# A change to a kernel

A Trainium2 kernel in Tile for eight cores. Each change is traced through the code before it is run; then its result is given, and at the end why.

## The inputs

From the reference program:

~~~python
D_MODEL = 1024
BATCH = 1
SEQ = 512
DEPTH = 1
N_META = 16
N_ATTN_HEADS = 16
QK_NOPE_DIM = 64
QK_ROPE_DIM = 32
QK_HEAD_DIM = QK_NOPE_DIM + QK_ROPE_DIM
V_HEAD_DIM = 64
Q_LORA_RANK = 384
KV_LORA_RANK = 256
ROPE_THETA = 10000.0
ATTN_WIDTH = N_ATTN_HEADS * V_HEAD_DIM
Q_BLOCK = 128
SSD_EXPAND = 2
SSD_WIDTH = SSD_EXPAND * D_MODEL
SSD_HEAD_DIM = 64
N_SSD_HEADS = SSD_WIDTH // SSD_HEAD_DIM
N_SSD_GROUPS = 4
D_STATE = 128
CONV_WIDTH = 5
CONV_DIM = SSD_WIDTH + 2 * N_SSD_GROUPS * D_STATE
CHUNK = 128
N_BRANCHES = 2
NORM_EPS = 1e-6
IN_SPLITS = (Q_LORA_RANK, KV_LORA_RANK, QK_ROPE_DIM, ATTN_WIDTH, SSD_WIDTH, CONV_DIM, 2 * N_SSD_HEADS, N_BRANCHES * D_MODEL)
IN_DIM = Q_LORA_RANK + KV_LORA_RANK + QK_ROPE_DIM + ATTN_WIDTH + SSD_WIDTH + CONV_DIM + 2 * N_SSD_HEADS + N_BRANCHES * D_MODEL
kernel_name = "hybrid_mla_ssd_meta_encoder"
_drawn_inputs = setup_float32
def setup_float32(seed: int = 0) -> dict:
    key = jax.random.key(0)
    ks = jax.random.split(key, 20)
    f32 = jnp.float32
    nrm = lambda k, shape, s: jax.random.normal(k, shape, f32) * s
    gain = lambda k, shape: 1.0 + 0.02 * jax.random.normal(k, shape, f32)
    u = jax.random.uniform(ks[10], (DEPTH, 2, N_SSD_HEADS), f32)
    dt0 = jnp.exp(u * (math.log(0.1) - math.log(0.001)) + math.log(0.001))
    dt_bias = dt0 + jnp.log(-jnp.expm1(-dt0))
    a_log = jnp.log(jax.random.uniform(ks[11], (DEPTH, 2, N_SSD_HEADS), f32, 1.0, 16.0))
    return {
        "x": jax.random.normal(ks[0], (BATCH, SEQ, D_MODEL), f32),
        "meta_tokens": nrm(ks[1], (N_META, D_MODEL), 1.0),
        "norm_w": gain(ks[2], (DEPTH, D_MODEL)),
        "w_in": nrm(ks[3], (DEPTH, D_MODEL, IN_DIM), D_MODEL ** -0.5),
        "q_norm_w": gain(ks[4], (DEPTH, Q_LORA_RANK)),
        "w_uq": nrm(ks[5], (DEPTH, Q_LORA_RANK, N_ATTN_HEADS * QK_HEAD_DIM), Q_LORA_RANK ** -0.5),
        "kv_norm_w": gain(ks[6], (DEPTH, KV_LORA_RANK)),
        "w_ukv": nrm(ks[7], (DEPTH, KV_LORA_RANK, N_ATTN_HEADS * (QK_NOPE_DIM + V_HEAD_DIM)), KV_LORA_RANK ** -0.5),
        "w_attn_proj": nrm(ks[8], (DEPTH, ATTN_WIDTH, D_MODEL), ATTN_WIDTH ** -0.5),
        "conv_w": nrm(ks[9], (DEPTH, CONV_WIDTH, CONV_DIM), CONV_WIDTH ** -0.5),
        "conv_b": nrm(ks[12], (DEPTH, CONV_DIM), 0.02),
        "dt_bias": dt_bias,
        "a_log": a_log,
        "d_skip": 1.0 + 0.1 * jax.random.normal(ks[13], (DEPTH, N_SSD_HEADS), f32),
        "ssd_norm_w": gain(ks[14], (DEPTH, SSD_WIDTH)),
        "w_ssd_proj": nrm(ks[15], (DEPTH, SSD_WIDTH, D_MODEL), SSD_WIDTH ** -0.5),
        "w_out": nrm(ks[16], (DEPTH, D_MODEL, D_MODEL), D_MODEL ** -0.5),
        "final_norm_w": gain(ks[17], (D_MODEL,)),
    }
def setup_float32(seed=0):
    import zlib
    import numpy as np
    out = dict(_drawn_inputs(seed))
    spreads = {}
    factors = {'meta_tokens': 3.518,
     'norm_w': 3.812,
     'q_norm_w': 8.0,
     'kv_norm_w': 8.0,
     'conv_b': 30.056,
     'ssd_norm_w': 46.888,
     'final_norm_w': 8.258,
     'd_skip': 8.0}
    for name, (base, spread) in spreads.items():
        noise = np.random.default_rng([zlib.crc32(name.encode()), seed]).standard_normal(out[name].shape)
        drawn = base * np.exp(spread * noise) if base else spread * noise
        out[name] = __import__('jax').numpy.asarray(drawn.astype(out[name].dtype))
    for name, factor in factors.items():
        out[name] = (out[name] * factor).astype(out[name].dtype)
    return out
def setup_inputs():
    return {k: jnp.asarray(v).astype(jnp.bfloat16) for k, v in setup_float32(0).items()}
~~~

## The kernel

This version passes the check below. Parts that the changes do not touch are left out, as marked.

~~~python
from contextlib import ExitStack
import numpy as np
import ml_dtypes
from concourse import mybir
import concourse.bass as bass
BF = mybir.dt.bfloat16
F32 = mybir.dt.float32
AF = mybir.ActivationFunctionType
OP = mybir.AluOpType
AX = mybir.AxisListType
ALL = ("core_a", "core_b", "hbm")
GROUPS = [list(range(8))]
EPS = 1e-6
def input_shard_spec():
    return {
        "x": (None, ALL, None),
        "w_uq": (None, None, ALL),
        "w_ukv": (None, None, ALL),
        "a_log": (None, None, ALL),
        "d_skip": (None, ALL),
        "ssd_norm_w": (None, ALL),
    }
# ... lines 23 to 34 left out
    cc = np.concatenate([cos, cos], 1)
# ... lines 36 to 43 left out
def kernel(tc, ins, outs):
# ... lines 45 to 54 left out
    with tc.sbuf_pool(name="sb", bufs=1) as sb, tc.sbuf_pool(name="work", bufs=3) as wk, \
            tc.psum_pool(name="ps", bufs=8) as pp, tc.manual_schedule(), ExitStack() as stack:
        n = [0]
        def st(shape, dt=BF, name=None):
            n[0] += 1
            return sb.tile(shape, dt, name=name or f"t{n[0]}")
        def bank(name="bank"):
            return pp.tile([128, 512], F32, name=name, tag="bank")
        dma = nc.sync.dma_start
        V, S, P, T = nc.vector, nc.scalar, nc.gpsimd, nc.tensor
        def dep(a, b, kind="NoSync"):
            tc.add_manual_dep(a.ins, b.ins.name, mybir.DependencyInfo(
                getattr(mybir.DependencyClass, kind), mybir.DependencyReason.DATA), reason="order")
        xo = st([80, 1024], name="xo")
        ones = st([128, 128], name="ones")
        V.memset(ones[:], 1.0)
        st4 = st([128, 16], F32, name="st4")
        S.preload_act_table_set("exp_and_others")
        sd = nc.scalar.dma_start
        tri = st([128, 5, 128], name="tri")
        ident = tri[:, 0, :]
        T1 = [tri[:, 1, :], tri[:, 3, :]]
        T2 = [tri[:, 2, :], tri[:, 4, :]]
        rowsv = st([8, 128], name="rowsv")
        rows2 = st([2, 128], name="rows2")
# ... lines 80 to 85 left out
        wl = sb.tile([128, 8, 736], BF, name="wl", tag="wl")
        dma(out=wl[:, :, 0:288], in_=wv[:, :, 384:672])
        sd(out=alog[:], in_=ins["a_log"][0].unsqueeze(0).broadcast_to([128, 2, 4]))
        sd(out=dtb[:], in_=ins["dt_bias"][0].rearrange("a b -> (a b)").unsqueeze(0).broadcast_to([80, 64]))
        dma(out=wl[:, :, 288:352], in_=wv[:, :, 6816:6880])
        pid = nc.sync.partition_id()
        grp = pid // 2
        wBC = sb.tile([128, 8, 2, 128], BF, name="wBC", tag="t1")
        wX = sb.tile([128, 8, 256], BF, name="wX", tag="t3")
        wZ = sb.tile([128, 8, 384], BF, name="wZ", tag="t5")
        wM = sb.tile([128, 8, 256], BF, name="wM", tag="t4")
# ... lines 97 to 99 left out
        dma(out=ropek[:], in_=ropek_d[bass.ds(pid * 80, 80), :])
        dma(out=nrw[:, 384:640], in_=ins["kv_norm_w"][0:1, :].broadcast_to([80, 256]))
        dsk = st([128, 4], name="dsk")
        sel = st([64, 2, 4], name="sel")
# ... lines 104 to 108 left out
        ropeq = st([64, 2, 512], name="ropeq")
        wA = st([128, 8, 1024], name="wA")
        wS = st([128, 16, 1024], name="wS")
        wO = st([128, 8, 1024], name="wO")
# ... lines 113 to 118 left out
        def more_loads(gate_on):
            first = dma(out=wl[:, :, 352:736], in_=wv[:, :, 0:384])
            dep(first, gate_on, "Sync")
            dma(out=nrw[:, 0:384], in_=ins["q_norm_w"][0:1, :].broadcast_to([80, 384]))
            dma(out=wZ[:, :, 0:256], in_=wv[:, :, bass.ds(pid * 256 + 1696, 256)])
            dma(out=wZ[:, :, 256:384], in_=wv[:, :, bass.ds(pid * 128 + 672, 128)])
            dma(out=sel[:], in_=sel_d[:, :, bass.ds(pid * 4, 4)])
            dma(out=dsk[:], in_=ins["d_skip"][0:1, :].broadcast_to([128, 4]))
            dma(out=cwr[1:6, 0:256], in_=cw[:, bass.ds(pid * 256, 256)])
            dma(out=cwr[1:6, 256:512].rearrange("t (b c) -> t b c", b=2),
# ... lines 129 to 136 left out
        def proj_loads(gate_on):
            first = dma(out=wBC[:, :, 0, :], in_=wv[:, :, bass.ds(grp * 128 + 5792, 128)])
            dep(first, gate_on, "Sync")
            dma(out=wBC[:, :, 1, :], in_=wv[:, :, bass.ds(grp * 128 + 6304, 128)])
            dma(out=wM[:], in_=wv[:, :, bass.ds(pid * 256 + 6880, 256)])
        def late_loads():
            for h in range(2):
                dma(out=xres[64 * h:64 * h + 64, :], in_=x[:, 512 * h:512 * h + 512])
                dma(out=fw[64 * h:64 * h + 64, :],
                    in_=ins["final_norm_w"][512 * h:512 * h + 512].unsqueeze(0).broadcast_to([64, 512]))
            dma(out=pair[:], in_=pair_d[:])
            late = []
            for dst, src, n_ in ((wS, wSv, 16), (wA, wAv, 8), (wO, wOv, 8)):
                for k in range(n_):
                    dd = dma(out=dst[:, k, :], in_=src[:, k, :])
# ... lines 152 to 162 left out
        def warm(cnt, cols=512):
            if not cnt:
                return
            b = bank("warm_ps")
            for _ in range(cnt):
                T.matmul(b[:, 0:cols], lhsT=ones[:], rhs=wd[:, 0:cols], start=True, stop=True)
        def rstd(dst, src, psum=False):
            r_, n_ = dst.shape[0], dst.shape[1]
            if psum:
                V.tensor_scalar(out=dst, in0=src, scalar1=EPS, scalar2=None, op0=OP.add)
            else:
                P.tensor_tensor(out=dst, in0=src, in1=epst[0:r_, 0:n_], op=OP.add)
            P.tensor_tensor(out=dst, in0=dst, in1=mhalf[0:r_, 0:n_], op=OP.pow)
        def hv(ap):
            return ap.rearrange("p (h q) -> p h q", h=4)
        def bc(ap, m=128):
            return ap.unsqueeze(2).broadcast_to([m, 4, 64])
        uT = st([128, 8, 528], name="uT")
        latT = st([128, 6, 8, 64], name="latT")
        grx = st([128, 8, 2, 64], name="grx")
        yrx = st([128, 8, 3, 64], name="yrx")
        orx = st([128, 8, 64], name="orx")
        cc = stack.enter_context(tc.collective(
            replica_groups=GROUPS, shared_outs=[uT[:], latT[:], grx[:], yrx[:], orx[:]], sems=6))
        slots = list(cc.sems)
        def send(dst, src, pat_kind, pat):
            sem = slots.pop(0)
            inc = cc.remote_dma_broadcast_einops(dst, src, remote_sem=sem, **{pat_kind: pat})
            cc.wait_inc(sem, inc, acquire=[dst])
        sqs = wk.tile([128, 1024], BF, name="sqs", bufs=1)
        S.activation(sqs[0:80, :], xo[:], AF.Square, scale=1.0 / 32, accum_out=st4[0:80, 0:1])
        rstd(st4[0:80, 1:2], st4[0:80, 0:1])
        ea = st([128, 2, 4], F32, name="ea")
        S.activation(ea[:], alog[:], AF.Exp)
        S.preload_act_table_set("softplus")
        warm(9)
        rows_ps = bank("rows_ps")
        T.matmul(rows_ps[:, 0:8], lhsT=rowsv[:], rhs=ident[0:8, 0:8], start=True, stop=True)
        vec = st([128, 8], F32, name="vec")
        V.tensor_copy(out=vec[:], in_=rows_ps[:, 0:8])
        dg = st([80, 80], name="dg")
        V.tensor_scalar(out=dg[:], in0=ident[0:80, 0:80], scalar1=st4[0:80, 1:2], scalar2=None, op0=OP.mult)
        uo = st([128, 8, 80], name="uo")
        for half in range(2):
# ... lines 207 to 210 left out
            uo_ev = V.tensor_tensor(out=uo[:, 4 * half:4 * half + 4, :], in0=bv,
                            in1=vec[:, 4 * half:4 * half + 4].unsqueeze(2).broadcast_to([128, 4, 80]), op=OP.mult)
            send(uT[:, 4 * half:4 * half + 4, 16:528].rearrange("p k (r t) -> p k r t", r=8),
                 uo[:, 4 * half:4 * half + 4, 0:64], "repeat", "R p k t -> S p k R t")
        more_loads(uo_ev)
        def ux(k):
            return uT[:, k, 16:528]
        def lx(k, c=None):
            v = latT[:, k].rearrange("p r f -> p (r f)")
            return v if c is None else v[:, 128 * c:128 * c + 128]
        pad = {}
        for nm in ("x0", "x1", "B", "C"):
# ... lines 223 to 233 left out
        P.memset(dt[:], 0.0)
        P.tensor_copy(out=uT[:, :, 0:16], in_=uo[:, :, 64:80])
        def in_proj(*pairs):
            bb = [(pad[nm], w, bank("in_ps"), bank("in_ps")) for nm, w in pairs]
            for kh in range(2):
                for pt, w, b, m in bb:
                    for k in range(4 * kh, 4 * kh + 4):
                        T.matmul(b[:, 0:264], lhsT=w[:, k, :], rhs=uT[:, k, 0:264], start=(k == 0), stop=(k == 7))
                        T.matmul(m[:, 0:264], lhsT=w[:, k, :], rhs=uT[:, k, 264:528], start=(k == 0), stop=(k == 7))
            for pt, w, b, m in bb:
                V.tensor_copy(out=pt[:, 2:266], in_=b[:, 0:264])
                V.tensor_copy(out=pt[:, 266:530], in_=m[:, 0:264])
# ... lines 246 to 253 left out
        dtl = st([80, 64], name="dtl")
        V.tensor_tensor(out=dtr[:], in0=kps[0:80, 288:352], in1=dtb[:], op=OP.add)
        S.activation(sqs[0:80, 0:256], kps[0:80, 0:256], AF.Square, scale=1.0 / 16, accum_out=st4[0:80, 4:5])
        S.activation(dtl[:], dtr[:], AF.Softplus)
        S.preload_act_table_set("silu_and_others")
        V.tensor_tensor(out=kr1[:], in0=kps[0:80, 256:288], in1=ropek[:, 0:32], op=OP.mult)
        V.tensor_tensor(out=kr2[:, 0:16], in0=kps[0:80, 272:288], in1=ropek[:, 32:48], op=OP.mult)
        V.tensor_tensor(out=kr2[:, 16:32], in0=kps[0:80, 256:272], in1=ropek[:, 48:64], op=OP.mult)
        V.tensor_tensor(out=kpe[:], in0=kr1[:], in1=kr2[:], op=OP.add)
        rstd(st4[0:80, 5:6], st4[0:80, 4:5])
        V.scalar_tensor_tensor(out=lat[:, 384:640], in0=kps[0:80, 0:256], scalar=st4[0:80, 5:6], in1=nrw[:, 384:640], op0=OP.mult, op1=OP.mult)
# ... lines 265 to 272 left out
        V.tensor_copy(out=lo[0:96, 5, :], in_=lv[0:96, 5, :])
        V.tensor_copy(out=lo[:, 3:5, :], in_=lv[:, 3:5, :])
        qps = bank("q_ps")
        for k in range(8):
            T.matmul(qps[0:80, 0:384], lhsT=uo[:, k, :], rhs=wl[:, k, 352:736], start=(k == 0), stop=(k == 7))
        S.activation(sqs[0:80, 0:384], qps[0:80, 0:384], AF.Square, scale=384.0 ** -0.5, accum_out=st4[0:80, 2:3])
        rstd(st4[0:80, 3:4], st4[0:80, 2:3])
        V.scalar_tensor_tensor(out=lat[:, 0:384], in0=qps[0:80, 0:384], scalar=st4[0:80, 3:4], in1=nrw[:, 0:384], op0=OP.mult, op1=OP.mult)
        diag = sb.tile([128, 20, 128], BF, name="diag", tag="t6")
        cvec = st([128, 26], F32, name="cvec")
        def mk_diag(j):
            for k in range(5):
                V.tensor_scalar(out=diag[:, 5 * j + k, :], in0=ident, scalar1=cvec[:, 6 * j + k + 1:6 * j + k + 2], scalar2=None, op0=OP.mult)
        zf = st([128, 3, 512], name="zf")
        def zproj(j):
            b = bank("z_ps")
            for k in range(8):
                T.matmul(b[:], lhsT=wZ[:, k, j * 128:(j + 1) * 128], rhs=ux(k), start=(k == 0), stop=(k == 7))
            S.activation(zf[:, j, :], b[:], AF.Silu)
        zproj(0)
        lps = bank("lat_ps")
# ... lines 294 to 296 left out
        lo_ev = V.tensor_copy(out=lo[:, 0:3, :], in_=lv)
        send(latT[:], lo[:, :, 0:64], "repeat", "R p k t -> S p k R t")
        proj_loads(lo_ev)
        late_loads()
# ... lines 301 to 305 left out
        V.tensor_copy(out=cvec[:], in_=cv_ps[:, 0:26])
# ... lines 307 to 309 left out
        for c in range(4):
            T.matmul(dp[:, c * 8:c * 8 + 8], lhsT=latT[0:64, 5, 2 * c:2 * c + 2, :].rearrange("p r f -> p (r f)"), rhs=selv, start=True, stop=True)
        T.matmul(dp[0:16, 32:40], lhsT=lo[0:64, 5, 64:80], rhs=selv, start=True, stop=True)
        V.tensor_copy(out=dt[:, :, 1:5, :], in_=dp[:, 0:32].rearrange("p (c d h) -> p d c h", c=4, d=2))
        V.tensor_copy(out=dt[0:16, :, 0, :], in_=dp[0:16, 32:40].rearrange("p (d h) -> p d h", d=2))
# ... lines 315 to 318 left out
        P.tensor_copy(out=wnp[:], in_=wuq[:, :, :, 0:64])
        P.tensor_copy(out=wpe[:, :, 0:2, :], in_=wuq[:, :, :, 64:96])
        P.tensor_copy(out=wpe[:, :, 2:4, 0:16], in_=wuq[:, :, :, 80:96])
        P.tensor_copy(out=wpe[:, :, 2:4, 16:32], in_=wuq[:, :, :, 64:80])
        P.tensor_copy(out=wkn[:], in_=wukv[:, :, :, 0:64])
        P.tensor_copy(out=wvv[:], in_=wukv[:, :, :, 64:128])
# ... lines 325 to 328 left out
        for d in range(2):
            V.scalar_tensor_tensor(out=dA[:, d], in0=dt[:, d], scalar=-1.0,
                                   in1=ea[:, d].unsqueeze(1).broadcast_to([128, 5, 4]), op0=OP.mult, op1=OP.mult)
        dAb = st([128, 2, 5, 4], name="dAb")
        V.tensor_copy(out=dAb[:], in_=dA[:])
        dskv = st([128, 2], F32, name="dskv")
        dskd = st([128, 2, 128], name="dskd")
        for a in range(2):
            P.tensor_copy(out=dskv[64 * a:64 * a + 64, :], in_=dsk[64 * a:64 * a + 64, :].rearrange("p (t a) -> p a t", a=2)[:, a, :])
        for t in range(2):
            P.tensor_scalar(out=dskd[:, t, :], in0=ident, scalar1=dskv[:, t:t + 1], scalar2=0.0, op0=OP.mult, op1=OP.add)
        ta = st([128, 2, 4, 4, 128], name="ta")
        for c in range(1, 5):
            for d in range(2):
                P.tensor_tensor(out=ta[:, d, c - 1], in0=T1[d].unsqueeze(1).broadcast_to([128, 4, 128]),
                                in1=dAb[:, d, c, :].unsqueeze(2).broadcast_to([128, 4, 128]), op=OP.mult)
        Bf = st([128, 528], name="Bf")
        Cf = st([128, 512], name="Cf")
        Bt = st([128, 5, 128], name="Bt")
        def conv_f(nm, dst, j):
            b = bank("cv_ps")
            for k in range(5):
                T.matmul(b[:], lhsT=diag[:, 5 * j + k, :], rhs=pad[nm][:, 16 + k:528 + k], start=(k == 0), stop=(k == 4))
            S.activation(dst, b[:], AF.Silu, bias=cvec[:, 6 * j:6 * j + 1])
        def conv_all(nm, dst, j):
            bb = [bank("cv_ps"), bank("cv_ps")]
            for k in range(5):
                for a in range(2):
                    T.matmul(bb[a][:, 0:264], lhsT=diag[:, 5 * j + k, :], rhs=pad[nm][:, 264 * a + k:264 * a + k + 264], start=(k == 0), stop=(k == 4))
            for a in range(2):
                S.activation(dst[:, 264 * a:264 * a + 264], bb[a][:, 0:264], AF.Silu, bias=cvec[:, 6 * j:6 * j + 1])
        def b_tok():
            b = bank("bt_ps")
            for c in range(4):
                T.matmul(b[:, c * 128:(c + 1) * 128], lhsT=Bf[:, 16 + c * 128:16 + (c + 1) * 128], rhs=ident, start=True, stop=True)
            V.tensor_copy(out=Bt[:, 1:5, :].rearrange("p a b -> p (a b)"), in_=b[:])
        xt = st([128, 5, 256], name="xt")
        xf = st([128, 2, 528], name="xf")
        def x_tok(t):
            b = bank("xt_ps")
            for c in range(4):
                T.matmul(b[:, c * 128:(c + 1) * 128], lhsT=xf[:, t, 16 + c * 128:16 + (c + 1) * 128], rhs=ident, start=True, stop=True)
            o_, i_ = xt[:, 1:5, t * 128:(t + 1) * 128], b[:].rearrange("p (c f) -> p c f", c=4)
            if t == 0:
                V.tensor_copy(out=o_, in_=i_)
            else:
                S.activation(o_, i_, AF.Copy)
        def meta_tok():
            b = bank("mt_ps")
            for i in range(3):
                T.matmul(b[0:16, i * 128:(i + 1) * 128], lhsT=(xf[:, i, 0:16] if i < 2 else Bf[:, 0:16]), rhs=ident, start=True, stop=True)
            V.tensor_copy(out=xt[0:16, 0, :], in_=b[0:16, 0:256])
            V.tensor_copy(out=Bt[0:16, 0, :], in_=b[0:16, 256:384])
        def qkv():
            kx, km = bank("kx_ps"), bank("km_ps")
# ... lines 384 to 386 left out
            for h in range(2):
                S.activation(kT[0:64, h, 0:512], kx[64 * h:64 * h + 64, :], AF.Copy)
                V.tensor_copy(out=kT[0:64, h, 512:528], in_=km[64 * h:64 * h + 64, 0:16])
            qn, qp = bank("qn_ps"), bank("qp_ps")
# ... lines 391 to 394 left out
            r1 = wk.tile([64, 512], BF, name="r1", bufs=1)
            r2 = wk.tile([64, 512], BF, name="r2", bufs=1)
            V.tensor_tensor(out=r1[:], in0=qp[0:64, :], in1=ropeq[:, 0, :], op=OP.mult)
            V.tensor_tensor(out=r2[:], in0=qp[64:128, :], in1=ropeq[:, 1, :], op=OP.mult)
            S.activation(qT[0:64, 0, :], qn[0:64, :], AF.Copy)
            S.activation(qT[0:64, 1, :], qn[64:128, :], AF.Copy)
            for h in range(2):
                V.tensor_tensor(out=qT[64:96, h, :], in0=r1[32 * h:32 * h + 32, :], in1=r2[32 * h:32 * h + 32, :], op=OP.add)
        def vproj():
            vb, vm = bank("v_ps"), bank("vm_ps")
            for c in range(4):
                for k in range(2):
                    T.matmul(vb[:, c * 128:(c + 1) * 128], lhsT=lx(3 + k, c), rhs=wvv[:, k].rearrange("p a b -> p (a b)"),
                             start=(k == 0), stop=(k == 1))
            for k in range(2):
                T.matmul(vm[0:16, 0:128], lhsT=lo[:, 3 + k, 64:80], rhs=wvv[:, k].rearrange("p a b -> p (a b)"), start=(k == 0), stop=(k == 1))
            for h in range(2):
                S.activation(Va[:, 0:4, h, 0:64], vb[:].rearrange("p (c h q) -> p c h q", c=4, h=2)[:, :, h, :], AF.Copy)
            V.tensor_copy(out=Va[0:16, 4, :, 0:64], in_=vm[0:16, 0:128].rearrange("p (h q) -> p h q", h=2))
        mx = st([128, 2, 4, 2], F32, name="mx")
        nmx = st([128, 2, 4], name="nmx")
        def smax(h):
            smb = bank("sm_ps")
            for c in range(4):
                b = bank("s_ps")
                T.matmul(b[:], lhsT=qT[0:96, h, c * 128:(c + 1) * 128], rhs=kT[0:96, h, 0:512], start=True, stop=True)
                T.matmul(smb[:, c * 16:c * 16 + 16], lhsT=qT[0:96, h, c * 128:(c + 1) * 128], rhs=kT[0:96, h, 512:528], start=True, stop=True)
                V.tensor_reduce(out=mx[:, h, c, 0:1], in_=b[:], axis=AX.X, op=OP.max)
            V.tensor_reduce(out=mx[:, h, :, 1:2], in_=smb[:, 0:64].rearrange("p (c f) -> p c f", c=4), axis=AX.X, op=OP.max)
            m2 = wk.tile([128, 4], F32, name="m2")
            V.tensor_tensor(out=m2[:].unsqueeze(2), in0=mx[:, h, :, 0:1], in1=mx[:, h, :, 1:2], op=OP.max)
            V.tensor_scalar(out=nmx[:, h, :], in0=m2[:], scalar1=-1.0, scalar2=None, op0=OP.mult)
        def mrow(h):
            mb = bank("mrow_ps")
            for c in range(4):
                T.matmul(mb[96:97, c * 128:(c + 1) * 128], lhsT=nmx[:, h, c:c + 1], rhs=ident, start=True, stop=True)
            S.activation(qT[96:97, h, :], mb[96:97, :], AF.Copy)
        PT = sb.tile([128, 5, 2, 512], BF, name="PT", tag="wl")
        expf = S.activation
        def st_exp(h, c):
            M = 128 if c < 4 else 16
            b = bank("st_ps")
            T.matmul(b[0:M, :], lhsT=kT[0:97, h, c * 128:c * 128 + M], rhs=qT[0:97, h, :], start=True, stop=True)
            expf(PT[0:M, c, h, :], b[0:M, :], AF.Exp, scale=96.0 ** -0.5)
        obk = {}
        pss = sb.tile([128, 2, 512], BF, name="pss", tag="t1")
        a2o = st([128, 8, 64], name="a2o")
        def psum_p(E, t, a=None):
            E.tensor_tensor(out=pss[:], in0=PT[:, t], in1=(pss[:] if a is None else PT[:, a]), op=OP.add)
        def pv(t, first=False, last=False):
            if first:
                obk[0] = bank("o_ps")
            M = 128 if t < 4 else 16
            for h in range(2):
                T.matmul(obk[0][64 * h:64 * h + 64, :], lhsT=Va[0:M, t, h, :], rhs=PT[0:M, t, h, :], start=first, stop=last)
        def pl(src, M, first=False, last=False):
            if first:
                obk[1] = bank("l_ps")
            for h in range(2):
                T.matmul(obk[1][64 * h:64 * h + 64, :], lhsT=ones[0:M, 0:64], rhs=src[0:M, h], start=first, stop=last)
        def attn_out():
            rl = sb.tile([128, 512], F32, name="rl", tag="t2")
            V.reciprocal(out=rl[:], in_=obk[1][:])
            V.tensor_tensor(out=rl[:], in0=rl[:], in1=zf[:, 2, :], op=OP.mult)
            V.tensor_tensor(out=a2o[:].rearrange("p s f -> p (s f)"), in0=obk[0][:], in1=rl[:], op=OP.mult)
            send(orx[:], a2o[:], "rearrange", "R p S f -> S p R f")
        a2g = st([128, 8, 2, 64], name="a2g")
        def gates():
            for t in range(2):
                b = bank("m_ps")
                for k in range(8):
                    T.matmul(b[:], lhsT=wM[:, k, t * 128:(t + 1) * 128], rhs=ux(k), start=(k == 0), stop=(k == 7))
                expf(a2g[:, :, t, :], b[:].rearrange("p (s f) -> p s f", s=8), AF.Tanh, scale=0.5)
        fac = st([128, 80], F32, name="fac")
        wfac = st([128, 28], F32, name="wfac")
        so = 48
        def factors():
            eb = bank("ex_ps")
            for o, w_, l_, d, c0, c1 in ((0, 16, T1[0], 0, 0, 4), (16, 12, T1[1], 1, 2, 5), (28, 12, ones[:], 0, 1, 4),
                                         (40, 8, ones[:], 1, 2, 4), (48, 16, T2[0], 0, 1, 5), (64, 16, T2[1], 1, 1, 5)):
                T.matmul(eb[:, o:o + w_], lhsT=l_, rhs=dAb[:, d, c0:c1, :], start=True, stop=True)
            expf(fac[:], eb[:, 0:80], AF.Exp)
            for o, w_, d, c0, c1 in ((0, 16, 0, 0, 4), (16, 12, 1, 2, 5)):
                V.tensor_tensor(out=wfac[:, o:o + w_].rearrange("p (c h) -> p c h", h=4),
                                in0=fac[:, o:o + w_].rearrange("p (c h) -> p c h", h=4), in1=dt[:, d, c0:c1, :], op=OP.mult)
        Gm = st([128, 2, 4, 128], name="Gm")
        def gmat():
            gb = bank("g_ps")
            for c in range(4):
                T.matmul(gb[:, c * 128:(c + 1) * 128], lhsT=Bf[:, 16 + c * 128:16 + (c + 1) * 128], rhs=Cf[:, c * 128:(c + 1) * 128], start=True, stop=True)
            for d in range(2):
                V.tensor_tensor(out=Gm[:, d], in0=gb[:].rearrange("p (c l) -> p c l", c=4),
                                in1=T2[d].unsqueeze(1).broadcast_to([128, 4, 128]), op=OP.mult)
        xdt = sb.tile([128, 2, 5, 256], BF, name="xdt", tag="t5")
        def xdt_c(c):
            for d in range(2):
                P.tensor_tensor(out=hv(xdt[:, d, c, :]), in0=hv(xt[:, c, :]), in1=bc(dt[:, d, c, :]), op=OP.mult)
        Hin = sb.tile([128, 2, 5, 256], BF, name="Hin", tag="t6")
        xwa = sb.tile([128, 8, 256], BF, name="xwa", tag="t1")
        xwb = sb.tile([128, 8, 256], BF, name="xwb", tag="t3")
        xws = {}
        def weigh(d, E):
            for s_ in (range(0, 4) if d == 0 else (4, 3, 2)):
                M = 16 if s_ == 0 else 128
                col = 4 * s_ if d == 0 else 16 + 4 * (s_ - 2)
                xw = (xwa if d == 0 else xwb)[:, s_, :]
                E.tensor_tensor(out=hv(xw[0:M, :]), in0=hv(xt[0:M, s_, :]), in1=bc(wfac[0:M, col:col + 4], M), op=OP.mult)
                xws[(d, s_)] = xw
        def state(d, c):
            s_ = c - 1 if d == 0 else c + 1
            M = 16 if s_ == 0 else 128
            hb = bank("h_ps")
            T.matmul(hb[:, 0:256], lhsT=Bt[0:M, s_, :], rhs=xws[(d, s_)][0:M], start=True, stop=True)
            if s_ == (0 if d == 0 else 4):
                S.activation(Hin[:, d, c, :], hb[:, 0:256], AF.Copy)
            else:
                col = 28 + 4 * (s_ - 1) if d == 0 else 40 + 4 * (s_ - 2)
                ht = wk.tile([128, 256], F32, name="ht", bufs=1)
                V.tensor_tensor(out=hv(ht[:]), in0=hv(Hin[:, d, s_, :]), in1=bc(fac[:, col:col + 4]), op=OP.mult)
                V.tensor_tensor(out=Hin[:, d, c, :], in0=ht[:], in1=hb[:, 0:256], op=OP.add)
        mms = {}
        def seg(c):
            sg = bank("seg_ps")
            for h in range(4):
                for d in range(2):
                    T.matmul(sg[:, h * 128:(h + 1) * 128], lhsT=ta[:, d, c - 1, h, :], rhs=T2[d], start=(d == 0), stop=(d == 1))
            ee = wk.tile([128, 4, 128], BF, name="ee", bufs=2)
            expf(ee[:].rearrange("p a b -> p (a b)"), sg[:], AF.Exp)
            for d in range(2):
                mm = wk.tile([128, 4, 128], BF, name="mm", bufs=6)
                V.tensor_tensor(out=mm[:], in0=ee[:], in1=Gm[:, d, c - 1, :].unsqueeze(1).broadcast_to([128, 4, 128]), op=OP.mult)
                mms[(c, d)] = mm
        ysf = st([128, 2, 512], name="ysf")
        yq = st([128, 2, 512], name="yq")
        a2y = st([128, 8, 3, 64], name="a2y")
        yo_t = {}
        def yoff(c):
            tts = yo_t[c] = []
            for d in ([0, 1] if c < 4 else [0]):
                fb = bank("yo_ps")
                T.matmul(fb[:, 0:256], lhsT=Cf[:, (c - 1) * 128:c * 128], rhs=Hin[:, d, c, :], start=True, stop=True)
                tt = wk.tile([128, 256], BF, name="tt", bufs=4)
                V.tensor_tensor(out=hv(tt[:]), in0=hv(fb[:, 0:256]), in1=bc(fac[:, so + 16 * d + 4 * (c - 1):so + 16 * d + 4 * c]), op=OP.mult)
                tts.append(tt)
        def ychunk(c):
            tts = yo_t[c]
            yb = bank("y_ps")
            cs = slice((c - 1) * 128, c * 128)
            for t in range(2):
                r_ = yb[:, t * 128:(t + 1) * 128]
                for i, tt in enumerate(tts):
                    T.matmul(r_, lhsT=tt[:, t * 128:(t + 1) * 128], rhs=ident, start=(i == 0), stop=False)
                for d in range(2):
                    for a in range(2):
                        h = 2 * t + a
                        T.matmul(r_[64 * a:64 * a + 64], lhsT=xdt[:, d, c, h * 64:h * 64 + 64], rhs=mms[(c, d)][:, h, :], start=False, stop=False)
                T.matmul(r_, lhsT=dskd[:, t, :], rhs=xf[:, t, 16 + (c - 1) * 128:16 + c * 128], start=False, stop=True)
            V.tensor_tensor(out=ysf[:, :, cs], in0=yb[:, 0:256].rearrange("p (t l) -> p t l", t=2), in1=zf[:, 0:2, cs], op=OP.mult)
            if c < 4:
                P.tensor_tensor(out=yq[:, :, cs], in0=ysf[:, :, cs], in1=ysf[:, :, cs], op=OP.mult)
            else:
                S.activation(yq[:, :, cs], ysf[:, :, cs], AF.Square)
            for t in range(2):
                V.tensor_scalar(out=a2y[:, 2 * c - 2:2 * c, t, :], in0=ysf[:, t, cs].rearrange("p (s f) -> p s f", s=2),
                                scalar1=cvec[:, 24 + t:25 + t], scalar2=None, op0=OP.mult)
        def yout():
            sb_ = bank("ssq_ps")
            for cs in (slice(0, 384), slice(384, 512)):
                for t in range(2):
                    T.matmul(sb_[:, cs], lhsT=ones[:], rhs=yq[:, t, cs], start=(t == 0), stop=(t == 1))
            S.activation(a2y[:, :, 2, :], sb_[:].rearrange("p (s f) -> p s f", s=8), AF.Copy)
            send(yrx[:], a2y[:], "rearrange", "R p S a f -> S p R a f")
        gate = sb.tile([128, 2, 512], BF, name="gate", tag="t4")
        def gate_in(br):
            b = bank("gt_ps")
            for h in range(2):
                for r in range(2):
                    for t in range(2):
                        T.matmul(b[64 * h:64 * h + 64, r * 256 + t * 128:r * 256 + t * 128 + 128],
                                 lhsT=grx[:, br * 4 + h * 2 + r, t, :], rhs=ident, start=True, stop=True)
            S.activation(gate[:, br, :], b[:], AF.Identity, bias=1.0)
        qkv()
        mk_diag(0)
        in_proj(("B", wBC[:, :, 0, :]))
        mk_diag(1)
        smax(0)
        in_proj(("C", wBC[:, :, 1, :]))
        mk_diag(2)
        mk_diag(3)
        smax(1)
        conv_all("x0", xf[:, 0, :], 0)
        conv_all("x1", xf[:, 1, :], 1)
        conv_all("B", Bf[:], 2)
        conv_f("C", Cf[:], 3)
        x_tok(0)
        x_tok(1)
        b_tok()
        meta_tok()
        mrow(0)
        mrow(1)
        factors()
        gmat()
        weigh(1, P)
        weigh(0, V)
        for c in range(1, 5):
            xdt_c(c)
        vproj()
        gates()
        state(0, 1)
        state(1, 3)
        seg(1)
        state(0, 2)
        state(1, 2)
        state(0, 3)
        state(1, 1)
        state(0, 4)
        send(grx[:], a2g[:], "rearrange", "R p S a f -> S p R a f")
        exps = [4, 0, 1, 2]
        for c in range(1, 5):
            yoff(c)
            if c < 4:
                seg(c + 1)
            for h in range(2):
                st_exp(h, exps[c - 1])
            if c in (2, 3):
                gate_in(c - 2)
            if c == 4:
                pv(4, first=True)
                pv(0)
                pl(PT[:, 4], 16, first=True)
            ychunk(c)
            if c == 3:
                psum_p(P, 0, 1)
        st_exp(0, 3)
        st_exp(1, 3)
        yout()
        psum_p(V, 2)
        pv(1)
        pv(2)
        pl(pss, 128)
        pv(3, last=True)
        pl(PT[:, 3], 128, last=True)
        rsum = st([1, 4, 2, 64], name="rsum")
        rg = st([128, 4], F32, name="rg")
        ysb = {}
        def ysp(g):
            ysb[g] = bank("ysp_ps")
            for k in range(4):
                kt = 4 * g + k
                for h in range(2):
                    T.matmul(ysb[g][64 * h:64 * h + 64, :], lhsT=yrx[:, kt // 2, kt % 2, :], rhs=wS[:, kt, 512 * h:512 * h + 512], start=(k == 0), stop=(k == 3))
        def ysum(g):
            if g == 0:
                V.tensor_scalar(out=acc[:], in0=ysb[g][:], scalar1=rg[:, 0:1], scalar2=None, op0=OP.mult)
            else:
                V.scalar_tensor_tensor(out=acc[:], in0=ysb[g][:], scalar=rg[:, g:g + 1], in1=acc[:], op0=OP.mult, op1=OP.add)
        attn_out()
        ysq = yrx[0:1, :, 2, :].rearrange("p (g e) f -> p g e f", e=2)
        V.tensor_tensor(out=rsum[:], in0=ysq[:, :, 0, :].unsqueeze(2).broadcast_to([1, 4, 2, 64]),
                        in1=ysq[:, :, 1, :].unsqueeze(2).broadcast_to([1, 4, 2, 64]), op=OP.add)
        acc = sb.tile([128, 512], F32, name="acc", tag="t2")
        rp = bank("rg_ps")
        for g_ in range(4):
            T.matmul(rp[:, g_:g_ + 1], lhsT=rsum[:, g_].rearrange("p a b -> p (a b)"), rhs=inv512[:], start=True, stop=True)
        rstd(rg[:], rp[:, 0:4], True)
        ysp(0)
        for g in range(1, 4):
            ysp(g)
            ysum(g - 1)
        ysum(3)
        mixs = st([128, 512], name="mixs")
        V.tensor_tensor(out=mixs[:], in0=acc[:], in1=gate[:, 1, :], op=OP.mult)
        yab = [bank("ya_ps"), bank("ya_ps")]
        for q in range(2):
            for k in range(8):
                for h in range(2):
                    T.matmul(yab[q][64 * h:64 * h + 64, 0:256], lhsT=orx[:, k, :], rhs=wA[:, k, 512 * h + 256 * q:512 * h + 256 * q + 256],
                             start=(k == 0), stop=(k == 7))
        mixa = st([128, 512], name="mixa")
        mT = st([128, 4, 2, 64], name="mT")
        ob = [bank("out_ps") for _ in range(2)]
        def mix(q):
            b = bank("mt_ps")
            cs = slice(256 * q, 256 * q + 256)
            V.tensor_tensor(out=mixa[:, cs], in0=yab[q][:, 0:256], in1=gate[:, 0, cs], op=OP.mult)
            for j in range(2):
                jj = 2 * q + j
                T.matmul(b[:, j * 128:(j + 1) * 128], lhsT=mixs[:, jj * 128:(jj + 1) * 128], rhs=ident, start=True, stop=False)
                T.matmul(b[:, j * 128:(j + 1) * 128], lhsT=mixa[:, jj * 128:(jj + 1) * 128], rhs=ident, start=False, stop=True)
            S.activation(mT[:, 2 * q:2 * q + 2].rearrange("p a b c -> p (a b c)"), b[:, 0:256], AF.Copy, scale=0.5)
        def outp(q, js):
            for j in js:
                for hh in range(2):
                    for h in range(2):
                        T.matmul(ob[q][64 * h:64 * h + 64, 0:256], lhsT=mT[:, j, hh, :],
                                 rhs=wO[:, hh * 4 + j, 512 * h + 256 * q:512 * h + 256 * q + 256], start=False, stop=(j == 3 and hh == 1))
# ... lines 691 to 699 left out
        for q in range(2):
            cs = slice(256 * q, 256 * q + 256)
            S.activation(sqs[:, 0:256], ob[q][:, 0:256], AF.Square, scale=1.0 / 32, accum_out=st4[:, 8 + q:9 + q])
            V.tensor_tensor(out=hf[:, cs], in0=ob[q][:, 0:256], in1=fw[:, cs], op=OP.mult)
        b = bank("fs_ps")
# ... lines 705 to 708 left out
        V.tensor_scalar(out=fo[:], in0=hf[:], scalar1=st4[:, 10:11], scalar2=None, op0=OP.mult)
        frx = sb.tile([128, 8, 512], BF, name="frx", tag="wl")
        stack.pop_all().close()
        with tc.collective(replica_groups=GROUPS, shared_outs=[frx[:]], sems=2) as c2:
            for h in range(2):
                ps_ = slice(64 * h, 64 * h + 64)
                inc = c2.remote_dma_broadcast_einops(frx[ps_], fo[ps_], remote_sem=c2.sems[h], repeat="R p f -> S p R f")
                c2.wait_inc(c2.sems[h], inc, acquire=[frx[ps_]])
        for h in range(2):
            dma(out=out[:, 512 * h:512 * h + 512].rearrange("(r t) c -> t r c", r=8), in_=frx[64 * h:64 * h + 64, :, :])
~~~

## The check

Each version is built for the chip and then run in the instruction-level simulator with its race detector on. The run must end, and the outputs must be finite and agree with the reference within bounds. A version can fail by a data race, a semaphore race, a deadlock, NaN or inf, wrong values, a read of memory that it has not written, or a refusal by the build. The simulator fills memory that was never written with NaN and refuses most reads of bytes that still belong to an earlier tile. Tile gives a tile its slot at its first write; tiles of one tag take their slots in the order in which the code first writes them, while other ready work may be reordered; a deadlock over slots is found when the kernel is built.

## Change 1, to the kernel above

~~~diff
--- before.py
+++ after.py
@@ -454,13 +454,14 @@
                 T.matmul(obk[1][64 * h:64 * h + 64, :], lhsT=ones[0:M, 0:64], rhs=src[0:M, h], start=first, stop=last)
         def attn_out():
             rl = sb.tile([128, 512], F32, name="rl", tag="t2")
-            V.reciprocal(out=rl[:], in_=obk[1][:])
-            V.tensor_tensor(out=rl[:], in0=rl[:], in1=zf[:, 2, :], op=OP.mult)
-            V.tensor_tensor(out=a2o[:].rearrange("p s f -> p (s f)"), in0=obk[0][:], in1=rl[:], op=OP.mult)
+            V.tensor_tensor(out=rl[:], in0=obk[0][:], in1=zf[:, 2, :], op=OP.mult)
+            ll = wk.tile([128, 512], F32, name="ht", bufs=1)
+            S.activation(ll[:], obk[1][:], AF.Copy)
+            P.tensor_tensor(out=a2o[:].rearrange("p s f -> p (s f)"), in0=rl[:], in1=ll[:], op=OP.divide)
             send(orx[:], a2o[:], "rearrange", "R p S f -> S p R f")
         a2g = st([128, 8, 2, 64], name="a2g")
-        def gates():
-            for t in range(2):
+        def gates(t):
+            if True:
                 b = bank("m_ps")
                 for k in range(8):
                     T.matmul(b[:], lhsT=wM[:, k, t * 128:(t + 1) * 128], rhs=ux(k), start=(k == 0), stop=(k == 7))
@@ -470,9 +471,11 @@
         so = 48
         def factors():
             eb = bank("ex_ps")
-            for o, w_, l_, d, c0, c1 in ((0, 16, T1[0], 0, 0, 4), (16, 12, T1[1], 1, 2, 5), (28, 12, ones[:], 0, 1, 4),
-                                         (40, 8, ones[:], 1, 2, 4), (48, 16, T2[0], 0, 1, 5), (64, 16, T2[1], 1, 1, 5)):
+            for o, w_, l_, d, c0, c1 in ((0, 16, T1[0], 0, 0, 4), (16, 12, T1[1], 1, 2, 5), (48, 16, T2[0], 0, 1, 5), (64, 16, T2[1], 1, 1, 5)):
                 T.matmul(eb[:, o:o + w_], lhsT=l_, rhs=dAb[:, d, c0:c1, :], start=True, stop=True)
+            T.matmul(eb[:, 28:52].rearrange("p (j d h) -> p j d h", j=3, d=2)[:, :, 0, :], lhsT=ones[:], rhs=dAb[:, 0, 1:4, :], start=True, stop=True)
+            for j in range(2):
+                T.matmul(eb[:, 32 + 8 * j:36 + 8 * j], lhsT=ones[:], rhs=dAb[:, 1, 3 - j, :], start=True, stop=True)
             expf(fac[:], eb[:, 0:80], AF.Exp)
             for o, w_, d, c0, c1 in ((0, 16, 0, 0, 4), (16, 12, 1, 2, 5)):
                 V.tensor_tensor(out=wfac[:, o:o + w_].rearrange("p (c h) -> p c h", h=4),
@@ -489,7 +492,7 @@
         def xdt_c(c):
             for d in range(2):
                 P.tensor_tensor(out=hv(xdt[:, d, c, :]), in0=hv(xt[:, c, :]), in1=bc(dt[:, d, c, :]), op=OP.mult)
-        Hin = sb.tile([128, 2, 5, 256], BF, name="Hin", tag="t6")
+        Hin = sb.tile([128, 5, 2, 256], BF, name="Hin", tag="t6")
         xwa = sb.tile([128, 8, 256], BF, name="xwa", tag="t1")
         xwb = sb.tile([128, 8, 256], BF, name="xwb", tag="t3")
         xws = {}
@@ -500,18 +503,26 @@
                 xw = (xwa if d == 0 else xwb)[:, s_, :]
                 E.tensor_tensor(out=hv(xw[0:M, :]), in0=hv(xt[0:M, s_, :]), in1=bc(wfac[0:M, col:col + 4], M), op=OP.mult)
                 xws[(d, s_)] = xw
-        def state(d, c):
-            s_ = c - 1 if d == 0 else c + 1
-            M = 16 if s_ == 0 else 128
-            hb = bank("h_ps")
-            T.matmul(hb[:, 0:256], lhsT=Bt[0:M, s_, :], rhs=xws[(d, s_)][0:M], start=True, stop=True)
-            if s_ == (0 if d == 0 else 4):
-                S.activation(Hin[:, d, c, :], hb[:, 0:256], AF.Copy)
-            else:
-                col = 28 + 4 * (s_ - 1) if d == 0 else 40 + 4 * (s_ - 2)
-                ht = wk.tile([128, 256], F32, name="ht", bufs=1)
-                V.tensor_tensor(out=hv(ht[:]), in0=hv(Hin[:, d, s_, :]), in1=bc(fac[:, col:col + 4]), op=OP.mult)
-                V.tensor_tensor(out=Hin[:, d, c, :], in0=ht[:], in1=hb[:, 0:256], op=OP.add)
+        hb = {}
+        def states():
+            for j in range(1, 5):
+                hb[j] = bank("h_ps")
+                for d, s_ in ((0, j - 1), (1, 5 - j)):
+                    if (d, s_) in xws:
+                        M = 16 if s_ == 0 else 128
+                        T.matmul(hb[j][:, 256 * d:256 * d + 256], lhsT=Bt[0:M, s_, :], rhs=xws[(d, s_)][0:M], start=True, stop=True)
+        def recur(j):
+            w_ = 512 if j < 4 else 256
+            if j == 1:
+                S.activation(Hin[:, 1].rearrange("p d f -> p (d f)"), hb[1][:], AF.Copy)
+                return
+            o_ = Hin[:, j].rearrange("p d f -> p (d f)")[:, 0:w_]
+            i_ = Hin[:, j - 1].rearrange("p d f -> p (d f)")[:, 0:w_]
+            col = 28 + 8 * (j - 2)
+            ht = wk.tile([128, 512], F32, name="ht", bufs=1)
+            V.tensor_tensor(out=ht[:, 0:w_].rearrange("p (h q) -> p h q", q=64), in0=i_.rearrange("p (h q) -> p h q", q=64),
+                            in1=fac[:, col:col + w_ // 64].unsqueeze(2).broadcast_to([128, w_ // 64, 64]), op=OP.mult)
+            V.tensor_tensor(out=o_, in0=ht[:, 0:w_], in1=hb[j][:, 0:w_], op=OP.add)
         mms = {}
         def seg(c):
             sg = bank("seg_ps")
@@ -532,7 +543,7 @@
             tts = yo_t[c] = []
             for d in ([0, 1] if c < 4 else [0]):
                 fb = bank("yo_ps")
-                T.matmul(fb[:, 0:256], lhsT=Cf[:, (c - 1) * 128:c * 128], rhs=Hin[:, d, c, :], start=True, stop=True)
+                T.matmul(fb[:, 0:256], lhsT=Cf[:, (c - 1) * 128:c * 128], rhs=Hin[:, c if d == 0 else 4 - c, d, :], start=True, stop=True)
                 tt = wk.tile([128, 256], BF, name="tt", bufs=4)
                 V.tensor_tensor(out=hv(tt[:]), in0=hv(fb[:, 0:256]), in1=bc(fac[:, so + 16 * d + 4 * (c - 1):so + 16 * d + 4 * c]), op=OP.mult)
                 tts.append(tt)
@@ -593,21 +604,20 @@
         mrow(0)
         mrow(1)
         factors()
+        weigh(0, V)
+        weigh(1, P)
         gmat()
-        weigh(1, P)
-        weigh(0, V)
         for c in range(1, 5):
             xdt_c(c)
         vproj()
-        gates()
-        state(0, 1)
-        state(1, 3)
+        gates(0)
+        states()
+        recur(1)
+        gates(1)
         seg(1)
-        state(0, 2)
-        state(1, 2)
-        state(0, 3)
-        state(1, 1)
-        state(0, 4)
+        recur(2)
+        recur(3)
+        recur(4)
         send(grx[:], a2g[:], "rearrange", "R p S a f -> S p R a f")
         exps = [4, 0, 1, 2]
         for c in range(1, 5):
~~~

### Trace

1. The hunks in order.
 - `attn_out`: V multiplies `obk[0]` by `zf[:, 2]` into `rl` (tag t2). S copies `obk[1]` into `ll`, a wk tile named "ht" (512 fp32). P divides into `a2o`.
 - `gates(t)`: one bank per call.
 - `factors`: columns 28 to 47 of `eb` are reordered by a strided-output matmul and two small ones.
 - `Hin` becomes `[128, 5, 2, 256]`.
 - `state` becomes `states` (four banks `hb[1..4]`) and `recur(j)`, with `ht` of 512 fp32.
 - `yoff` reads `Hin[:, c if d == 0 else 4 - c, d, :]`.
 - The call order of `weigh`, `gmat`, `gates` and the recurrence changes.

2. Do the new `eb` columns cover 28 to 47 exactly once? The view `eb[:, 28:52]` as (j=3, d=2, h=4), taken at d=0, addresses 28–31, 36–39 and 44–47. The loop writes 32–35 (j=0, `dAb[:, 1, 3]`) and 40–43 (j=1, `dAb[:, 1, 2]`). The view's unused part, 48–51, is d=1 and belongs to the T2[0] matmul at 48–63. With 0–15, 16–27 and 64–79, the `expf(fac[:], eb[:, 0:80]` read finds every column written. Output and rhs are both `[128, 3, 4]`.

3. Does `start=True` on these disturb neighbours? The Trainium skill's PSUM page says that `first_mm` clears the written bits over the bank, not the data. Every matmul here is a one-instruction group, so no later one accumulates and the cleared bits cost nothing. A strided output sets bits only on its own columns.

4. Are the decays the right ones? Before, forward source `s_` used `dAb[:, 0, s_]` and backward source `s_` used `dAb[:, 1, s_]`.
 - recur(2): col 28, 8 heads: 28–31 is forward chunk 1, 32–35 is backward chunk 3. The old `state(0, 2)` had s_=1 and `state(1, 2)` had s_=3. Agreed.
 - recur(3): col 36: forward 2, backward 2; old `state(0, 3)` and `state(1, 1)`. Agreed.
 - recur(4): col 44, w_=256, four heads: forward 3; old `state(0, 4)`. Agreed.
 `wfac` still reads columns 0–27, which did not move.

5. `states` by hand. j=1: (0,0) with M=16 into columns 0–255, (1,4) into 256–511. j=2: (0,1), (1,3). j=3: (0,2), (1,2). j=4: (0,3), and (1,1) is absent from `xws`, since `weigh(1, P)` fills 4, 3, 2. So `hb[4]` has only 256 written columns. Is the other half read? `recur(4)` takes `hb[j][:, 0:w_]` with w_=256, so no. `recur(1)` reads all 512 of `hb[1]`, both halves written. Both groups in a bank are single matmuls on disjoint columns.

6. `Hin` reads. Row j, half d=1 holds the backward state for chunk 4−j: j=1 from source 4 is the state for chunk 3. `yoff(1)` reads `Hin[:, 3, 1]`, `yoff(2)` row 2, `yoff(3)` row 1; `yoff(4)` runs only d=0 on row 4. Rows 1 to 3 are complete and row 4's first half is written. `Hin[:, 0]` and `Hin[:, 4, 1]` stay unwritten and unread, because `recur` takes source row j−1 ≥ 1 and j=4 uses 256 columns. In each row (d f) is contiguous, 512 elements, eight heads of 64, matching the eight `fac` columns.

7. Could four banks held together run the eight-slot tag into a cycle? Allocation order around there: v_ps, vm_ps, m_ps, hb1, hb2, hb3, hb4, m_ps, seg_ps, then yoff's. The ninth, seg_ps, needs an earlier slot such as v_ps, which S frees after vproj's copies, or m_ps(0), freed by gates(0)'s Tanh. yo_ps of `yoff(1)` needs further slots: vm_ps (V copy), m_ps, hb1. `hb[1]` is freed by S in `recur(1)`, which precedes seg(1)'s Exp on S. On V the order is weigh(0), gmat, vm copy, seg(1)'s products, recur(2..4), then the yoff products. V's seg(1) products wait only on S, and S on T's seg(1) matmuls, which need no V work of recur. `yoff(1)` d=1 on T waits for recur(3), whose inputs T issued in `states`. Every edge points back in code order.

8. The moved `weigh`. T's `states` waits at (1,4) for P, whose queue has weigh(1) before `xdt_c`. `wfac` and `xt` (x_tok, meta_tok) are written before both calls. `xwa` (t1) follows `wBC`, whose last read is `in_proj(("C", ...` earlier on T; `xwb` (t3) has the same place after `wX`. `pss` (t1) is first written at c=3, after the `states` reads of `xwa`. `Hin` (t6) is now first written by S in `recur(1)`, after the conv matmuls that read `diag`. That closes the shared tags t1, t3 and t6.

9. `gates(0)` and `gates(1)` both precede `send(grx[:], a2g[:]`, so both t slices are written. `gate` (t4) comes after the last `wM` read.

10. `attn_out` operands. V's multiply has one PSUM input, `obk[0]`; S reads PSUM `obk[1]`; P reads only `rl` and `ll` in SBUF, as the PSUM page's ban on GpSimd requires. `obk[1]` is filled on all 128 partitions by the two h halves, the last being `pl(PT[:, 3], 128, last=True)`. V's read of `obk[0]` may run while T writes `obk[1]`, a different bank. The divisor is a sum of exponentials with the row maximum folded in through row 96 of qT, so it is positive. o·z/l equals the old o·(1/l)·z up to rounding.

11. Is divide legal on P? The Trainium skill does not say which ALU ops GpSimd takes; `rstd` already issues `OP.pow` there on fp32 tiles. Nothing printed forbids divide; a residue of doubt remains.

12. Slots there. If "ht" is the tag, `ll` has the shape and bufs of `recur`'s `ht`; S's copy waits for V's recur(4) read, long past. `rl` (t2) is now last read by P, and `acc` (t2) is first written by V in `ysum(0)`, so V waits for P's divide, which waits for S's copy and T's `pl`. P's later `rstd(rg[:]` pow sits behind the divide but needs only V's add, which precedes `ysum(0)`. No loop. Growth in wk is 1 KiB per partition; the total cannot be formed from the printed lines.

13. Lines 691 to 699 and the body of `qkv` are partly unseen; they print no use of `hb` or `Hin` that can be judged.

14. Weighing: no fault was found in indices, coverage, slot order or operand placement. The riskiest new access is `recur(4)` on the half-written `hb[4]`, closed by `w_ = 512 if j < 4 else 256`. The remaining risk is a build refusal over divide or space. The forecast is that the version should pass.

Verdict before the run: it passes the check (chance of passing: 86 in 100).

### Result

The version was refused by the build.

~~~text
AssertionError: tensor_tensor on nc.gpsimd: divide with in0 dt.float32, in1 dt.float32 and out dt.bfloat16 has no Pool-engine datapath: with a floating-point out the Pool engine runs only pow, or add, subtract and mult on floating-point inputs (neuron-cc: NCC_IBIR766 "the Pool engine only supports pow/add/subtract/mult for float TensorTensor", or NCC_IXCG966 / NCC_IXCG083 when in0 is a 32- or 64-bit integer); use nc.vector.tensor_tensor
~~~

## Trying a fix

The build refuses a `tensor_tensor` on `nc.gpsimd` with op divide, in0 and in1 float32 and out bfloat16. The change's last arithmetic line in `attn_out` is that call: `rl` and `ll` are F32 tiles, `a2o` takes the default BF, and P is `nc.gpsimd`. For a floating-point out Pool runs only pow, add, subtract and mult, so the `OP.pow` of `rstd`, to which step 11 appealed, says nothing of divide. No other printed P call divides. One repair is to form `rl / ll` on an engine that has the operation; the message names `nc.vector.tensor_tensor`. Moving this one instruction to V keeps the multiply-first order and the S copy of `obk[1]`, and both inputs are in SBUF. Keeping it on P would need a reciprocal first and then a mult, with more lines altered.

~~~diff
--- before.py
+++ after.py
@@ -458,5 +458,5 @@
             ll = wk.tile([128, 512], F32, name="ht", bufs=1)
             S.activation(ll[:], obk[1][:], AF.Copy)
-            P.tensor_tensor(out=a2o[:].rearrange("p s f -> p (s f)"), in0=rl[:], in1=ll[:], op=OP.divide)
+            V.tensor_tensor(out=a2o[:].rearrange("p s f -> p (s f)"), in0=rl[:], in1=ll[:], op=OP.divide)
             send(orx[:], a2o[:], "rearrange", "R p S f -> S p R f")
         a2g = st([128, 8, 2, 64], name="a2g")
~~~

The refusal names the Pool datapath, and no divide remains there. V waits for S's copy, which needs T's last `pl` and, for its slot, V's recur(4) read, long past; `rl` and the later `acc` of tag t2 are then both used by V in code order, so no cycle appears. No tile is added. The refusal came while the instructions were being written down, so a lack of SBUF space for the wider `ht`, or a fault in the state recurrence, could still be hidden. Both look unlikely. Chance of passing: 85 in 100.

The patched version stopped with an error in the simulator.

~~~text
concourse.bass_interp.WorkerFailure: Worker process crashed during simulation: 1 (exit code 1), 2 (exit code 1), 3 (exit code 1), 4 (exit code 1), 6 (exit code 1), 7 (exit code 1), 8 (exit code 1)
Worker 1 raised NotImplementedError: DVE TensorTensor wait:S[Activation_88]>=47 out=[dt.bfloat16@a2o_469_set:[[512, 128], [1, 512]]] in=[dt.float32@rl_1028_set:[[512, 128], [1, 512]], dt.float32@ht_1030_set:[[512, 128], [1, 512]]] op=AluOpType.divide  update:S[DVE_88]++1 layer=timed_kernel: divide has no VectorE implementation on trn2 (neuron-cc rejects it); use GpSimd
(The other workers' errors are in this exception's `raised`, and on stderr.)
~~~

### A second try, on top of the first

The run shows that the first patch cleared the build's refusal but fell short: it moved the divide from Pool to V, and `AluOpType.divide` has no VectorE implementation on trn2. Worker 1 raised this at the same instruction, with float32 `rl` and `ht` (the tile held in `ll`) in and bfloat16 `a2o` out; the other workers' errors are not shown. The message's advice of GpSimd cannot serve, since the build had refused divide there for a floating-point out. So neither engine divides here, and the operation itself must go. The kernel before the change used `V.reciprocal`, which works on V, and mult is one of the operations that Pool runs on float inputs. Taking the reciprocal of `ll` in place and multiplying on P gives the same quotient up to rounding, and keeps the S copy, the multiply-first order and the last step on P.

~~~diff
--- before.py
+++ after.py
@@ -458,5 +458,6 @@
             ll = wk.tile([128, 512], F32, name="ht", bufs=1)
             S.activation(ll[:], obk[1][:], AF.Copy)
-            V.tensor_tensor(out=a2o[:].rearrange("p s f -> p (s f)"), in0=rl[:], in1=ll[:], op=OP.divide)
+            V.reciprocal(out=ll[:], in_=ll[:])
+            P.tensor_tensor(out=a2o[:].rearrange("p s f -> p (s f)"), in0=rl[:], in1=ll[:], op=OP.mult)
             send(orx[:], a2o[:], "rearrange", "R p S f -> S p R f")
         a2g = st([128, 8, 2, 64], name="a2g")
~~~

Reciprocal on V and a float mult on P both occur in the version that passed. The order is S copy, V reciprocal, P mult, then `send`; V's write of `acc` in `rl`'s slot waits for P, whose mult needs nothing later. The build had finished before and the simulator reached `attn_out`, so space and the recurrence's operands hold. Values and races after this point remain unchecked, a small risk. Chance of passing: 93 in 100.

The patched version passed the check.

The run confirms that a V reciprocal followed by a float mult on P builds, runs and agrees with the reference within bounds; the patched version was not run on a chip. The patch cures the fault. It gives up the single divide and puts one instruction back on V. The S copy stays, although `V.reciprocal` could read `obk[1]` directly, as it did before the change. The change's other hunks passed together with this one.

## Why change 1 failed

The deciding rule comes from the two messages together: for this fp32-to-bfloat16 `tensor_tensor`, divide is open neither to Pool, where the build refuses it, nor to VectorE on trn2. The quotient therefore has to be formed from other operations; the patch that passed uses a reciprocal on V and a mult on P. Before change 1 the lines were protected by exactly that: V took `V.reciprocal` of `obk[1]` and then multiplied twice, with no divide anywhere.

On a chip. The build refuses this version, so no program exists and nothing reaches a chip.

The trace in hindsight. Step 11 reached the right line and asked the right question, then answered it with "`rstd` already issues `OP.pow` there on fp32 tiles" and "Nothing printed forbids divide", leaving only "a residue of doubt". That inferred one op from another and took the absence of a printed rule for permission. Pow on Pool shows that pow is accepted and nothing about divide.

The printed code gave a warning: every other printed Pool `tensor_tensor` is add, mult or pow, and the original division used `V.reciprocal`, so divide was an op that no printed line had used on any engine. The first try's run showed that the same doubt applied to V.

Step 14 called `recur(4)` the riskiest new access. It did keep a build refusal over divide as a remaining risk, beside space, but still forecast a pass. The patched version passed with the recurrence hunks unchanged, so that access was not at fault.

To carry over. When a change brings in an elementwise float `tensor_tensor` or moves it to Pool, check the op itself on that engine: by the builder's message Pool takes only pow, add, subtract and mult with a floating-point out. Another op working there, such as pow, is no evidence for divide, and V has no divide on trn2 either; a reciprocal on V and a mult is a form that passed here.
